# A change to a kernel

A Trainium2 kernel in raw Bass. Each change is traced through the code before it is run; then its result is given, and at the end why.

## The inputs

From the reference program:

~~~python
D_MODEL = 1024
BATCH = 1
SEQ = 256
DEPTH = 2
HEAD_DIM = 64
ATTN_Q_HEADS = D_MODEL // (2 * HEAD_DIM)
ATTN_KV_HEADS = max(1, ATTN_Q_HEADS // 4)
RET_HEADS = D_MODEL // (2 * HEAD_DIM)
ATTN_WIDTH = ATTN_Q_HEADS * HEAD_DIM
KV_WIDTH = ATTN_KV_HEADS * HEAD_DIM
RET_WIDTH = RET_HEADS * HEAD_DIM
MIX_WIDTH = ATTN_WIDTH + RET_WIDTH
IN_SPLITS = (ATTN_WIDTH,
             ATTN_WIDTH + KV_WIDTH,
             ATTN_WIDTH + 2 * KV_WIDTH,
             ATTN_WIDTH + 2 * KV_WIDTH + RET_WIDTH,
             ATTN_WIDTH + 2 * KV_WIDTH + 2 * RET_WIDTH,
             ATTN_WIDTH + 2 * KV_WIDTH + 3 * RET_WIDTH)
IN_WIDTH = ATTN_WIDTH + 2 * KV_WIDTH + 4 * RET_WIDTH
WINDOW = 128
ATTN_BLOCK = 128
RET_CHUNK = 128
ROPE_THETA = 10000.0
RET_THETA = 10000.0
D_FF = ((8 * D_MODEL // 3 + 127) // 128) * 128
LN_EPS = 1e-5
GN_EPS = 1e-6
DEEPNORM_ALPHA = (2 * DEPTH) ** 0.25
DEEPNORM_BETA = (8 * DEPTH) ** -0.25
A_HEADS = 6
A_NOPE = 64
A_ROPE = 32
A_V = 64
def setup_inputs(seed=0):
    out = dict(first_inputs(seed))
    for name, value in second_inputs(seed + 1).items():
        if name != "x":
            out[name + "_2"] = value
    return out
def setup_inputs(seed=0):
    import zlib
    import numpy as np
    out = dict(_drawn_inputs(seed))
    spreads = {}
    factors = {'attn_sinks': 8.0, 'b_ada_2': 5.918, 'q_norm_g_2': 8.0, 'kv_norm_g_2': 8.0}
    for name, (base, spread) in spreads.items():
        noise = np.random.default_rng([zlib.crc32(name.encode()), seed]).standard_normal(out[name].shape)
        drawn = base * np.exp(spread * noise) if base else spread * noise
        out[name] = __import__('jax').numpy.asarray(drawn.astype(out[name].dtype))
    for name, factor in factors.items():
        out[name] = (out[name] * factor).astype(out[name].dtype)
    return out
~~~

## The kernel

This version passes the check below. Parts that the changes do not touch are left out, as marked.

~~~python
import math
from contextlib import ExitStack
import numpy as np
import concourse.bass as bass
from concourse import mybir
F32 = mybir.dt.float32
F32R = mybir.dt.float32r
ALU = mybir.AluOpType
ACT = mybir.ActivationFunctionType
AX_X = mybir.AxisListType.X
P = 128
S = 256
TT = S // P
D = 1024
KT = D // P
HD = 64
DEPTH = 2
F = 2816
FU = 256
ROUNDS = F // FU
TAIL = 4
UNIT = KT * FU
HALF = 512
ALPHA = (2 * DEPTH) ** 0.25
LN_EPS = 1e-5
GN_EPS = 1e-6
RMS_EPS = 1e-6
NEG = -1e30
TAKEN = -3e38
TOPK = min(256, S // 4)
TOPK_PARTS = 4
A_TILE, B_TILE = 0, 1
ATTN1_HEADS, KV1_HEADS, RET_HEADS = 8, 2, 8
QA, KA, VA, QR, KR, VR, GR = 0, 512, 640, 768, 1280, 1792, 2304
IN1 = 2816
A_HEADS, A_NOPE, A_ROPE, B_HEADS, C_HEADS, IDX_HEADS = 6, 64, 32, 6, 4, 8
A_HD = A_NOPE + A_ROPE
CQ, CKV, KROPE, QB, KB, VB, QC, KC, VC, QI, KI, WI, GATE = (
    0, 768, 1024, 1056, 1440, 1824, 2208, 2464, 2720, 2976, 3488, 3552, 3560)
Q_LORA, KV_LORA = 768, 256
R_CQ, R_CKV = 0, 768
R_QA, R_VA = 0, 576
R_VB, R_KR, R_WI = 1024, 1408, 1440
R_VC = 1448
R_ROW = 1704
C_QI, C_KI, C_QKB, C_QKC = 0, 4, 5, 11
C_TILES = 15
MOD = 3 * D
MOD_CHUNKS = 16
MOD_STEPS = MOD_CHUNKS // 2
MOD_W = MOD // MOD_CHUNKS
STAGES = [("ffn", 0, 1), ("mix1", 0, 2), ("ffn", 0, 3), ("ffn", 1, 1), ("mix1", 1, 2), ("ffn", 1, 3),
          ("mix2", 0, 0), ("mix2", 1, 0)]
FIRST2, LAST = 6, 7
KIND = [k for k, _, _ in STAGES]
LAYER = [l for _, l, _ in STAGES]
STEPS = {"W": [(0, (0, 1, 2, 3)), (1, (0, 1)), (1, (2, 3))],
         "B": [(0, (0, 1, 2)), (1, (0, 1)), (1, (2,))],
         "A": [(0, (0, 1, 2)), (1, (0, 1)), (1, (2,))],
         "C": [(0, (0, 1)), (1, (0, 1))]}
RET_STEPS = [(0, 0), (0, 1), (1, 1)]
IDX_STEPS = [(0, (0, 1, 2, 3)), (1, (0, 1)), (1, (2, 3))]
GROUP_HEADS = {"W": 8, "A": 6, "B": 6, "C": 4}
GROUP_COL = {"W": 0, "A": 0, "B": 384, "C": 768}
YPARTS = {"mix1": [(0, 1, 2, 3), (4, 5, 6, 7)], "mix2": [(0, 1, 2), (3, 4, 5), (6, 7)]}
BLOCKS = {"mix1": {"KV": ([("KV", 0)], 0, 256, (4, 4), (0, 256)),
                   "QA": ([("QA", 0), ("QA", 1)], 0, 512, (5, 1), (0, 0)),
                   "QR": ([("QR", 0), ("QR", 1)], 0, 512, (0, 5), (0, 0)),
                   "KR": ([("KR", 0), ("KR", 1)], 0, 512, (4, 5), (0, 0)),
                   "VR": ([("VR", 0), ("VR", 1)], 0, 512, (4, 5), (0, 0)),
                   "GR": ([("GR", 0), ("GR", 1)], 0, 512, (4, 5), (0, 0))},
          "mix2": {"L0": ([("L0", 0), ("L0", 1)], 0, 512, (4, 0), (0, 0)),
                   "L1": ([("L1", 0), ("L1", 1)], 0, 512, (5, 1), (0, 0)),
                   "VBX": ([("VBX", 0), ("VBX", 1)], 0, 424, (5, 4), (0, 0)),
                   "UQ0": ([("UQ", 0)], 0, 288, (4, 5), (0, 0)),
                   "UQ1": ([("UQ", 1)], 0, 288, (4, 5), (0, 0)),
                   "UK": ([("UKV", 0)], 0, 384, (4, 5), (0, 0)),
                   "UV": ([("UKV", 0)], 384, 384, (4, 5), (0, 0)),
                   "VC": ([("VC", 0)], 0, 256, (4, 5), (0, 0))}}
TURNED = {("QB", 0): (4, C_QKB, 2), ("QB", 1): (5, C_QKB + 2, 2), ("QB", 2): (4, C_QKB + 4, 2),
          ("QI", 0): (5, C_QI, 2), ("QI", 1): (4, C_QI + 2, 2), ("KI", 0): (5, C_KI, 1),
          ("QC", 0): (4, C_QKC, 2), ("QC", 1): (5, C_QKC + 2, 2),
# ... lines 83 to 114 left out
FIRST_UNITS, FIRST_KS = 2, 4
def xt(s, i):
    return [("xt", s, i, h) for h in range(2)]
# ... lines 118 to 151 left out
def row(s, name, i):
    return [("row", s, name, i, h) for h in range(len(BLOCKS[KIND[s]][name][0]))]
# ... lines 154 to 191 left out
def listed(order, s):
    def part(w):
        return tuple(part(v) for v in w.split("/")) if "/" in w else int(w) if w.isdigit() else w
    jobs = []
    for w in order.split():
        to = s + (w[0] == "+")
        if to < len(KIND):
            kind, *rest = w.lstrip("+").split(":")
            jobs.append((kind, to, *(part(v) for v in rest)))
    return jobs
def mix1_jobs(s):
    return listed(MIX1_ORDER, s)
def mix2_jobs(s):
    return listed(MIX2_ORDER, s) + ([("gains", s + 1)] if s < LAST else [])
JOBS = []
# ... lines 207 to 222 left out
def columns_of(job):
    kind, s = job[:2]
    ks, width, _ = unit_shape(*unit_of(job))
    if kind == "row":
        return ks * BLOCKS[KIND[s]][job[2]][2]
    return ks * width * (2 if kind == "T" else 1)
def uses(jobs):
    units, first, last, streamed = [], {}, {}, [0]
    for j, job in enumerate(jobs):
        got = unit_of(job)
        if got is not None:
            if got not in first:
                first[got] = j
                units.append(got)
            last[got] = j
        streamed.append(streamed[-1] + (columns_of(job) if got is not None else 0))
    assert [last[u] for u in units] == sorted(last[u] for u in units), "units are given back in order"
    return units, first, last, streamed
SLOTS = 5
SPLIT_BEHIND = 5 * 1024
SBUF_FIRST, SLOTS_AT, SBUF_END = 8320, 9216, 229368
IDLE_START, IDLE_FIRST = 8, 4
def with_splits(jobs):
    units, first, last, streamed = uses(jobs)
    placed, places, at = set(jobs), [[] for _ in jobs], 0
# ... lines 248 to 261 left out
JOBS = with_splits(JOBS)
UNITS, FIRST_USE, LAST_USE, _ = uses(JOBS)
NUMBER = {u: n for n, u in enumerate(UNITS)}
for kind_ in ("hi", "lo"):
    assert [q[1:] for q in JOBS if q[0] == kind_] == [(*u, h) for u in UNITS[FIRST_UNITS:] for h in range(2)], "split in order"
SLOT = [n % SLOTS for n in range(len(UNITS))]
AFTER = [n - SLOTS if n >= SLOTS else None for n in range(len(UNITS))]
LANDINGS = []
for n_, u_ in enumerate(UNITS):
    before = [LANDINGS[m] for m in range(n_) if SLOT[m] == SLOT[n_]]
    LANDINGS.append((before[-1] if before else 0) + (16 * len(unit_shape(*u_)[2]) if n_ >= FIRST_UNITS else 0))
def gu_bank(s, r, i):
    return 4 + (r if s > 0 and r < 2 else i)
class Counts:
    def __init__(self):
        self.total, self.value = {}, {}
    def add(self, name, key, n=1):
        self.total[name] = self.total.get(name, 0) + n
        self.value[name, key] = self.total[name]
    def so_far(self, name):
        return self.total.get(name, 0)
COUNT = Counts()
TURN = {}
BANK_BEFORE = {}
SCORES_BEFORE = {}
STEP_BEFORE = {}
BUFFER, BUFFER_BEFORE = {}, {}
READ_BEFORE = {}
ENDS = {}
def turn_banks_of(job):
    kind, s = job[:2]
    return {"xt": ((job[-1] + (job[2] if s == 0 else 0)) % 2 if kind == "xt" else 0,), "ht": (0,), "spread": (1,), "tr": (0, 1), "turn": (0, 1),
            "trret": (job[-1] % 2,) if kind == "trret" else (), "trlat": (job[-1] % 2,) if kind == "trlat" else (),
            "trA": (job[-1] % 2,) if kind == "trA" else (),
            "ycols": ((job[2] + job[3]) % 2,) if kind == "ycols" and KIND[s] == "mix1" and job[3] == 1 else ()}.get(kind, ())
# ... lines 297 to 299 left out
    for j, job in enumerate(JOBS):
# ... lines 301 to 413 left out
at = COUNT.value
# ... lines 415 to 425 left out
        at = T1_DECAY + (h % 2 * 4 + h // 2) * 256
        tab1[:, at:at + 256] = np.where(col >= row, np.exp((col - row) * log_gamma[h]), 0.0) * HD ** -0.5
    pos = np.arange(S, dtype=np.float64)[:, None]
    def rotation(freqs):
        ang = (pos.astype(np.float32) * freqs.astype(np.float32)[None, :]).astype(np.float64)
        both = np.concatenate([np.cos(ang), np.sin(ang)], axis=1)
        return both.reshape(TT, P, -1).transpose(1, 0, 2).reshape(P, -1)
# ... lines 433 to 439 left out
        at = T2_B + (h % 2 * 3 + h // 2) * 256
        tab2[:, at:at + 256] = np.where(times > 0, log_times - slopes[h] * back, NEG)
    for h in range(C_HEADS):
        at = T2_C + (h % 2 * 2 + h // 2) * 256
        tab2[:, at:at + 256] = np.where(back >= 0, -slopes[B_HEADS + h] * back, NEG)
    tab2[:, T2_ROPE:T2] = rotation(10000.0 ** (-np.arange(0, A_ROPE, 2) / A_ROPE))
    return tab1.astype(np.float32), tab2.astype(np.float32), np.eye(P, dtype=np.float32)
def head_of(group, pair, half):
    return pair + 4 * half if group == "W" else 2 * pair + half
class Steps:
    def __init__(self, eng, sem, marks):
        self.eng, self.sem, self.marks, self.n = eng, sem, marks, 0
    def wait(self, instruction):
        instruction.then_inc(self.sem, 1)
        self.n += 1
        self.eng.wait_ge(self.sem, self.n)
    def settle(self):
        self.eng.sem_inc(self.marks, 1)
def build(nc, t, out):
    with ExitStack() as ctx:
        place = [SBUF_FIRST]
        def sb(name, shape, dt=F32, offset=None):
            size = 4 * math.prod(shape[1:])
            if offset is None:
                offset = place[0]
                place[0] += size
                assert place[0] <= SBUF_END, (name, place[0])
            return nc.alloc_sbuf_tensor_at(name, shape, dt, offset=offset), offset
        def sem(name):
            return ctx.enter_context(nc.semaphore(name))
# ... lines 470 to 476 left out
        y, _ = sb("y", [P, TT, D])
        col_hi, _ = sb("col_hi", [P, KT, S], F32R)
        col_lo, _ = sb("col_lo", [P, KT, S], F32R)
        lat_hi, lat_at = sb("lat_hi", [P, KT, S], F32R)
        lat_lo, _ = sb("lat_lo", [P, KT, S], F32R)
        arena, _ = sb("arena", [P, 10880])
        att, _ = sb("att", [P, 3, 2, HALF])
        table, _ = sb("table", [P, max(T1, T2)])
        ident, _ = sb("ident", [P, P])
        ones, _ = sb("ones", [P, P])
        norm_g, _ = sb("norm_g", [P, D])
        norm_b, _ = sb("norm_b", [P, D])
        mod, _ = sb("mod", [P, MOD])
        small, _ = sb("small", [P, 62])
        prob_t = att[:, 2, :, :]
        h_rows = att[:, 0:2, :, :].rearrange("p t a b -> p t (a b)")
        silu_rows = arena[:, 0:512].rearrange("p (a n) -> p a n", a=2)
        hidden = arena[:, 512:1536].rearrange("p (r t n) -> p r t n", r=2, t=TT)
        rows1 = arena[:, 0:TT * IN1].rearrange("p (t n) -> p t n", t=TT)
        o = TT * IN1
        q1_t = arena[:, o:o + 1024].rearrange("p (j s) -> p j s", j=4)
        k1_t = arena[:, o + 1024:o + 1280]
        qr_t = arena[:, o + 1280:o + 2304].rearrange("p (j s) -> p j s", j=4)
        kr_t = arena[:, o + 2304:o + 3328].rearrange("p (j s) -> p j s", j=4)
        rot_tmp = arena[:, o + 3328:o + 3840]
        square = arena[:, o + 3840:o + 4352]
        decayed = mod[:, :].rearrange("p (q f j s) -> p q f j s", q=3, f=2, j=4)
        rows2 = arena[:, 0:TT * R_ROW].rearrange("p (t n) -> p t n", t=TT)
        o = TT * R_ROW + KT * S
        cols2 = arena[:, o:o + C_TILES * S].rearrange("p (j s) -> p j s", j=C_TILES)
        ka = arena[:, o:o + TT * A_HEADS * A_HD].rearrange("p (t h d) -> p t h d", t=TT, h=A_HEADS)
        o += C_TILES * S
        idx_score = arena[:, o:o + 512].rearrange("p (t s) -> p t s", t=TT)
        not_taken = arena[:, o + 512:o + 1024].rearrange("p (t s) -> p t s", t=TT)
        rope_tmp = arena[:, o + 1024:o + 1536]
        gate_t = arena[:, TT * R_ROW:TT * R_ROW + KT * S].rearrange("p (k s) -> p k s", k=KT)
        lat_f, _ = sb("lat_rows", [P, 2, KT * S], F32, lat_at)
        qa_t = lat_f[:, 0, 0:A_HEADS * S].rearrange("p (h s) -> p h s", h=A_HEADS)
        ka_t = lat_f[:, 1, 0:A_HEADS * S].rearrange("p (h s) -> p h s", h=A_HEADS)
        lat_spare = lat_f[:, :, A_HEADS * S:KT * S]
        ada_w = mod[:, 0:KT * MOD_W].rearrange("p (k n) -> p k n", k=KT)
        ada_sum = mod[:, KT * MOD_W:(KT + 1) * MOD_W]
        ada_row = mod[0:1, (KT + 1) * MOD_W:(KT + 2) * MOD_W]
        ada_bias = mod[0:1, (KT + 2) * MOD_W:(KT + 3) * MOD_W]
        mod_rows = nc.dram_tensor("mod_rows", (DEPTH, MOD), F32, kind="Internal").ap()
        gain_gate = mod[:, 2 * D:3 * D]
        def shift_scale(s):
            return table[:, 0:2 * D] if s == FIRST2 else mod[:, 0:2 * D]
        room = [[few_first, 0], [small, 0]]
        def few(n):
            place_ = next(v for v in room if v[1] + n <= v[0].shape[1])
            place_[1] += n
            return place_[0][:, place_[1] - n:place_[1]]
        stats = few(TT * 12).rearrange("p (t a b) -> p t a b", t=TT, a=2)
        gn_sum = few(TT * 8).rearrange("p (t h) -> p t h", t=TT)
        gn_var = few(TT * 8).rearrange("p (t h) -> p t h", t=TT)
        gn_rstd = few(TT * 8).rearrange("p (t h) -> p t h", t=TT)
        lat_var = few(TT * 2).rearrange("p (t a) -> p t a", t=TT)
        lat_rstd = few(TT * 2).rearrange("p (t a) -> p t a", t=TT)
        row_max = few(TT * 8).rearrange("p (t h) -> p t h", t=TT)
        neg_max = {g: few(TT * 8).rearrange("p (t h) -> p t h", t=TT) for g in "ABC"}
        row_sum = {g: few(TT * 8).rearrange("p (t h) -> p t h", t=TT) for g in "ABC"}
        neg_max["W"], row_sum["W"] = neg_max["A"], row_sum["A"]
        row_inv = few(TT * 8).rearrange("p (t h) -> p t h", t=TT)
        sink_e = few(TT * 8).rearrange("p (t h) -> p t h", t=TT)
        sinks = few(8)
        top8 = few(8)
        idx_w = few(TT * 8).rearrange("p (t h) -> p t h", t=TT)
        c_raw = few(KT)
        c_silu = few(KT)
        minus_half = few(8)
        mean_var = few(TT * 2).rearrange("p (t a) -> p t a", t=TT)
        rstd = few(TT)
        ps = ctx.enter_context(nc.psum_tensor("ps", [P, 8, HALF], F32))
        landed = [sem(f"w_landed{j}") for j in range(SLOTS)]
        hi_ready, lo_ready, used = sem("w_hi_ready"), sem("w_lo_ready"), sem("w_used")
        turned, free = [sem("turned0"), sem("turned1")], [sem("free0"), sem("free1")]
        (group_done, silu_done, hidden_done, copied, hi_part, scores, score_free, maxed, probs, mixed, read_out,
         weighed, y_cols, ret_mixed, half_sum, var_ready, rstd_ready, h_ready, x_ready, y_ready, rope_done, rotated, idx_w_ready,
         idx_summed, rope_a_done, rope_k_done, squares, latent, folded, mod_summed, mod_row) = (
            sem(n) for n in ("group_done", "silu_done", "hidden_done", "copied", "hi_part", "scores", "score_free", "maxed",
                             "probs", "mixed", "read_out", "weighed", "y_cols", "ret_mixed", "half_sum", "var_ready", "rstd_ready",
# ... lines 559 to 564 left out
        params_in, sinks_in, gains_in, mod_in, gate_in, chunk_in, bias_in, mod_stored = (
            sem(n) for n in ("norm_params_landed", "sinks_landed", "latent_gains_landed", "shift_scale_landed",
                             "gate_landed", "ada_chunk_landed", "ada_bias_landed", "mod_stored"))
# ... lines 568 to 571 left out
        def half_of(tile, n, h):
            ks, width, _ = unit_shape(*UNITS[n])
            whole = tile[:, 0:ks * width].rearrange("p (k n) -> p k n", k=ks)
            if UNITS[n][1][0] in ("down", "out"):
                return whole[:, :, h * HALF:(h + 1) * HALF]
            return whole[:, h * ks // 2:(h + 1) * ks // 2, :]
        def bank(b, n=HALF):
            return ps[:, b, 0:n]
        def by_pair(tile, t_, group, pairs):
            if group == "W":
                v = tile[:, t_, :].rearrange("p (f j) -> p f j", f=2)
            else:
                v = tile[:, t_, :].rearrange("p (j f) -> p f j", f=2)
            return v[:, :, pairs[0]:pairs[-1] + 1]
        def sink_of(pairs):
            return sinks.rearrange("p (f j) -> p f j", f=2)[:, :, pairs[0]:pairs[-1] + 1]
        def sum_banks(s, i):
            return {("ffn", 0): 0, ("ffn", 1): 2}.get((KIND[s], i), (4, 0)[i])
        block = ctx.enter_context(nc.Block())
        @block.sync
        def _(sp):
            def x_load(i, h):
                cols = slice(h * HALF, (h + 1) * HALF)
                sp.dma_start(x[:, i, cols], t["x"][0, i * P:(i + 1) * P, cols]).then_inc(x_in[i][h], 16)
            def first_load(p):
                n, k = divmod(p, FIRST_KS)
                dst = raw[n][:, k * HALF:(k + 1) * HALF].rearrange("p (a f) -> p a f", a=2)
                row = n * HALF + k * P
                src = t["ffn1_w_gu"][0, row:row + P, :].rearrange("p (a f) -> p a f", a=2)[:, :, 0:FU]
                sp.dma_start(dst, src).then_inc(first_in[p], 16)
# ... lines 602 to 630 left out
            for i in range(TT):
                for hf in range(2):
                    cols = slice(hf * HALF, (hf + 1) * HALF)
                    sp.wait_ge(x_ready, at["x_ready", (LAST + 1, i, hf)])
                    sp.sem_inc(s_marks, 1)
                    sp.dma_start(out[0, i * P:(i + 1) * P, cols], x[:, i, cols]).then_inc(out_landed, 16)
            sp.wait_ge(out_landed, 2 * 16 * TT)
        @block.tensor
        def _(pe):
            in_tile = set()
            def three(dst, a_hi, a_lo, b_hi, b_lo, start, stop):
                pe.matmul(dst, a_hi, b_hi, start=start, stop=False)
                pe.matmul(dst, a_hi, b_lo, start=False, stop=False)
                return pe.matmul(dst, a_lo, b_hi, start=False, stop=stop)
            def keep_warm(times, b):
                for _ in range(times):
                    pe.matmul(bank(b, P), ones[:, :], ones[:, :], start=True, stop=True)
            def parts_of(n):
                ks, width, _ = unit_shape(*UNITS[n])
                return [w[SLOT[n]][:, 0:ks * width].rearrange("p (k n) -> p k n", k=ks) for w in (w_hi, w_lo)]
            def unit_ready(n, j, h):
                if FIRST_USE[UNITS[n]] == j and n >= FIRST_UNITS:
                    pe.wait_ge(lo_ready, 2 * (n - FIRST_UNITS) + h + 1)
            def tile_ready(s, i, hf):
                if (s, i, hf) not in in_tile:
                    in_tile.add((s, i, hf))
                    b, n = TURN["xt", s, i, hf][0]
                    pe.wait_ge(free[b], n + 1)
            def bank_ready(group):
                if BANK_BEFORE[group] is not None:
                    name, value = BANK_BEFORE[group]
                    pe.wait_ge({"hidden": hidden_done, "copied": copied}[name], value)
            def signal_end(last, n, j, group):
                if LAST_USE[UNITS[n]] == j:
                    last.then_inc(used, 1)
                elif group in ENDS:
                    last.then_inc(group_done, 1)
            def rows_by(n, j, group, i, dst, a_hi, a_lo, kts, cols, start, stop):
                hi, lo = parts_of(n)
                tok = slice(i * P, (i + 1) * P)
# ... lines 671 to 695 left out
            def turn(job, which, tiles):
                b, n = TURN[job][which]
                if n > 0:
                    pe.wait_ge(free[b], n)
                for src, c in tiles:
                    width = math.prod(src.shape[1:])
                    last = pe.transpose(ps[0:width, 6 + b, c:c + P], src, ident[:, :])
                last.then_inc(turned[b], 1)
            def turns_done(job):
                for b, n in TURN[job]:
                    pe.wait_ge(free[b], n + 1)
            def scores_free(job):
                if SCORES_BEFORE[job]:
                    pe.wait_ge(score_free, SCORES_BEFORE[job])
# ... lines 710 to 712 left out
            for j, job in enumerate(JOBS):
                kind, s = job[:2]
                got = unit_of(job)
                if got is not None:
                    n = NUMBER[got]
                    unit_ready(n, j, 0)
                if kind == "xt":
                    i, hf = job[2:]
                    src = h_rows if KIND[s] == "mix2" else x
                    if s == 0:
                        pe.wait_ge(x_in[i][hf], 16)
                    elif KIND[s] == "mix2":
                        pe.wait_ge(h_ready, at["h_ready", (s, i, hf)])
                    else:
                        pe.wait_ge(x_ready, at["x_ready", (s, i, hf)])
                    turn(job, 0, [(src[:, i, (4 * hf + k) * P:(4 * hf + k + 1) * P], k * P) for k in range(4)])
                elif kind == "gu":
                    r, i, h = job[2:]
                    if h == 0:
                        bank_ready((s, r, i))
                    b = gu_bank(s, r, i)
                    rows_by(n, j, (s, r, i), i, bank(b), col_hi, col_lo, range(4 * h, 4 * h + 4), slice(0, 512), h == 0, h == 1)
                elif kind == "ht":
                    r = job[2]
                    pe.wait_ge(hidden_done, at["hidden", (s, r, 1)])
                    turn(job, 0, [(hidden[:, r % 2, i, f * P:(f + 1) * P], f * S + i * P) for f in range(2) for i in range(TT)])
                elif kind == "spread":
                    b, m = TURN[job][0]
                    pe.wait_ge(mod_summed, at["modsum", ("modsum", s, job[2])])
                    pe.wait_ge(free[b], m)
                    pe.matmul(bank(7, MOD_W), ones[:, :], ada_sum, start=True, stop=True).then_inc(turned[b], 1)
                elif kind == "down":
                    r, i = job[2:]
                    turns_done(("ht", s, r))
                    q = 2 * (r % 4)
                    wide(n, j, s, ("down", r), i, lat_hi, lat_lo, (q, q + 1), r == 0, r == ROUNDS - 1)
                elif kind == "T":
                    name = got[1]
                    b, _, tiles = TURNED[name]
                    bank_ready((s, name, None))
                    hi, lo = parts_of(n)
                    for c in range(tiles):
                        for k in range(KT):
                            if c == 0 and k == KT // 2:
                                unit_ready(n, j, 1)
                            last = three(ps[:, b, c * S:(c + 1) * S], hi[:, k, c * P:(c + 1) * P], lo[:, k, c * P:(c + 1) * P],
                                         col_hi[:, k, :], col_lo[:, k, :], k == 0, k == KT - 1)
                    last.then_inc(used, 1)
                elif kind == "row":
                    name, i, h = job[2:]
                    units, c0, width, banks, places = BLOCKS[KIND[s]][name]
                    if h == 0:
                        bank_ready((s, name, i))
                    if name == "UQ0":
                        for hf in range(2):
                            turns_done(("trlat", s, i, hf))
                    ks = unit_shape(*got)[0]
                    src, first = {"UQ": (("lat"), 0), "UK": ("lat", 6), "UV": ("lat", 6)}.get(name[:2], ("col", ks * h))
                    a_hi, a_lo = (lat_hi, lat_lo) if src == "lat" else (col_hi, col_lo)
                    rows_by(n, j, (s, name, i), i, ps[:, banks[i], places[i]:places[i] + width], a_hi, a_lo,
                            range(first, first + ks), slice(c0, c0 + width), h == 0, h == len(units) - 1)
                elif kind == "tr":
# ... lines 775 to 917 left out
                    def ready(h):
                        if o_ == 0 and i == 0:
                            bank_ready((s, "out", 0, h))
                        if o_ == 0 and i == 1 and h == 0:
                            pe.wait_ge(score_free, SCORES_BEFORE[job])
                    wide(n, j, s, ("out", o_), i, lat_hi, lat_lo, (2 * o_, 2 * o_ + 1), o_ == 0, o_ == 3, ready)
        @block.scalar
        def _(act):
            def split(n, h):
                j = SLOT[n]
                if h == 0:
                    act.wait_ge(landed[j], LANDINGS[n])
                act.activation(half_of(w_hi[j], n, h), half_of(raw[j], n, h), ACT.Copy).then_inc(hi_ready, 1)
            def turn_wait(job, which=0):
                b, n = TURN[job][which]
                act.wait_ge(turned[b], n + 1)
                return b
            def turn_copy(job, dst, src_n, which=0, rows=P):
                b = turn_wait(job, which)
                act.activation(dst, ps[0:rows, 6 + b, 0:src_n], ACT.Copy).then_inc(free[b], 1)
            def group_end(group):
                name, value = ENDS[group]
                act.wait_ge(ends[name], value)
            def first_split(p):
                n, k = divmod(p, FIRST_KS)
                act.wait_ge(first_in[p], 16)
                piece = slice(k * HALF, (k + 1) * HALF)
                act.activation(w_hi[n][:, piece], raw[n][:, piece], ACT.Copy).then_inc(first_hi, 1)
            for j, job in enumerate(JOBS):
# ... lines 947 to 951 left out
                elif kind == "xt":
                    i, hf = job[2:]
                    b = turn_wait(job)
                    act.activation(col_hi[:, 4 * hf:4 * hf + 4, i * P:(i + 1) * P],
                                   bank(6 + b).rearrange("p (k s) -> p k s", k=4), ACT.Copy).then_inc(hi_part, 1)
                    if (s, i, hf) == (0, 1, 1):
                        act.wait_ge(c_in, 16)
# ... lines 959 to 972 left out
                elif kind == "T":
# ... lines 974 to 977 left out
                    act.activation(dst[:, first:first + tiles, :],
                                   bank(b, tiles * S).rearrange("p (t n) -> p t n", t=tiles), func).then_inc(copied, 1)
                elif kind == "row" and job[4] == len(BLOCKS[KIND[s]][job[2]][0]) - 1:
                    name, i, _ = job[2:]
# ... lines 982 to 1004 left out
                elif kind == "idx":
# ... lines 1006 to 1010 left out
                    else:
                        for b, n in TURN[("turn",) + before[1:]]:
                            act.wait_ge(turned[b], n + 1)
                    prob = att[:, BUFFER[job], :, :]
                    n = len(pairs) * (i + 1) * P
                    for half in range(2):
                        act.wait_ge(scores, SCORES_BEFORE[job] + half + 1)
                        act.activation(prob[:, half, 0:n], bank(half, n), ACT.Relu).then_inc(score_free, 1)
                elif kind == "score":
                    group, m = job[2:]
# ... lines 1021 to 1050 left out
                elif kind == "trlat":
                    i, hf = job[2:]
                    b = turn_wait(job)
                    act.activation(lat_hi[:, 4 * hf:4 * hf + 4, i * P:(i + 1) * P],
                                   bank(6 + b).rearrange("p (k s) -> p k s", k=4), ACT.Copy).then_inc(hi_part, 1)
                elif kind == "trA":
                    g = job[2]
# ... lines 1058 to 1061 left out
                elif kind == "attn":
                    i = job[2]
                    act.wait_ge(mixed, at["mixed", (s, "W", 2 * i)])
                    act.activation(y[:, i, 0:HALF], bank(2 + i), ACT.Copy).then_inc(read_out, 1)
                elif kind == "mix" and job[2] != "W" and job[3] in (0, len(STEPS[job[2]]) - 1):
                    group, m = job[2:]
                    i, c, n = STEPS[group][m][0], GROUP_COL[group], GROUP_HEADS[group] * HD
                    act.wait_ge(x_ready, at["x_ready", (s, i, 1)])
                    act.wait_ge(mixed, at["mixed", job[1:]])
                    act.activation(y[:, i, c:c + n], bank(2 + i, n), ACT.Copy).then_inc(read_out, 1)
                elif kind == "ycols":
                    i, part = job[2:]
                    tiles = YPARTS[KIND[s]][part]
                    if TURN[job]:
                        src = bank(6 + turn_wait(job), len(tiles) * P)
                    else:
                        src = y[:, i, tiles[0] * P:(tiles[-1] + 1) * P]
# ... lines 1079 to 1085 left out
        def _(dve):
            steps = Steps(dve, v_steps, v_marks)
            tt, stt, ts = dve.tensor_tensor, dve.scalar_tensor_tensor, dve.tensor_scalar
            def split(n, h):
                j = SLOT[n]
                dve.wait_ge(hi_ready, 2 * (n - FIRST_UNITS) + h + 1)
                tt(half_of(w_lo[j], n, h), half_of(raw[j], n, h), half_of(w_hi[j], n, h).bitcast(F32), ALU.subtract)\
                    .then_inc(lo_ready, 1)
            def first_split(p):
                n, k = divmod(p, FIRST_KS)
                dve.wait_ge(first_hi, p + 1)
                piece = slice(k * HALF, (k + 1) * HALF)
                tt(w_lo[n][:, piece], raw[n][:, piece], w_hi[n][:, piece].bitcast(F32), ALU.subtract).then_inc(first_lo, 1)
            def lo_part(key, src, hi, lo, b):
                dve.wait_ge(hi_part, at["hi_part", key])
                tt(lo, src, hi.bitcast(F32), ALU.subtract).then_inc(free[b], 1)
            def norm(s, i):
                name, value = ENDS["sums", s, i]
                b = sum_banks(s, i)
                halves = [slice(h * HALF, (h + 1) * HALF) for h in range(2)]
                for h, cols in enumerate(halves):
# ... lines 1107 to 1111 left out
                    if KIND[s] == "mix2":
                        if i == 0 and h == 0:
                            dve.wait_ge(gate_in, at["gateload", ("gateload", s)])
                        steps.wait(stt(y[:, i, cols], gain_gate[:, cols], 1.0, total, ALU.add, ALU.mult))
                        total = y[:, i, cols]
                    steps.wait(stt(y[:, i, cols], x[:, i, cols], ALPHA, total, ALU.mult, ALU.add))
                    last = dve.bn_stats(stats[:, i, h, :], y[:, i, cols])
                    if h == 1:
                        steps.wait(last)
                steps.settle()
                steps.wait(dve.bn_aggr(mean_var[:, i, :], stats[:, i, :, :]))
                ts(mean_var[:, i, 1:2], mean_var[:, i, 1:2], LN_EPS, None, ALU.add).then_inc(var_ready, 1)
                mu = mean_var[:, i, 0:1]
# ... lines 1125 to 1130 left out
                for cols in halves:
# ... lines 1132 to 1134 left out
                    else:
                        last = stt(y[:, i, cols], y[:, i, cols], mu, norm_g[:, cols], ALU.subtract, ALU.mult)
                steps.wait(last)
                dve.wait_ge(rstd_ready, at["rstd", ("norm", s, i)])
                for cols in halves:
# ... lines 1140 to 1142 left out
                    else:
                        stt(x[:, i, cols], y[:, i, cols], rstd[:, i:i + 1], norm_b[:, cols], ALU.mult, ALU.add)\
                            .then_inc(x_ready, 1)
            def rope(x1, x2, whole, sin, shape, cos_whole, tmp1, tmp2):
                tt(tmp1, x2, sin.to_broadcast(shape), ALU.mult)
                steps.wait(tt(tmp2, x1, sin.to_broadcast(shape), ALU.mult))
                steps.wait(tt(whole, whole, cos_whole, ALU.mult))
                tt(x1, x1, tmp1, ALU.subtract)
                return tt(x2, x2, tmp2, ALU.add)
            dve.memset(minus_half, -0.5).then_inc(const_ready, 1)
            dve.memset(ones[:, :], 1.0).then_inc(const_ready, 1)
            for j, job in enumerate(JOBS):
                kind, s = job[:2]
                if kind == "first":
                    first_split(job[2])
                elif kind == "lo":
                    split(NUMBER[job[1:3]], job[3])
                elif kind == "xt":
                    i, hf = job[2:]
                    tiles, toks = slice(4 * hf, 4 * hf + 4), slice(i * P, (i + 1) * P)
                    b = TURN[job][0][0]
                    lo_part(job, bank(6 + b).rearrange("p (k s) -> p k s", k=4), col_hi[:, tiles, toks],
                            col_lo[:, tiles, toks], b)
                elif kind == "gu" and job[4] == 1:
                    r, i, _ = job[2:]
                    nth = at["silu", (s, r, i)]
                    if r >= 2:
                        b, n = TURN["ht", s, r - 2][0]
                        dve.wait_ge(turned[b], n + 1)
                    dve.wait_ge(silu_done, nth)
                    stt(hidden[:, r % 2, i, :], silu_rows[:, nth % 2, :], 0.5, ps[:, gu_bank(s, r, i), FU:2 * FU],
                        ALU.mult, ALU.mult).then_inc(hidden_done, 1)
                elif kind == "ht":
                    q = 2 * (job[2] % 4)
                    b = TURN[job][0][0]
                    lo_part(job, bank(6 + b), lat_hi[:, q:q + 2, :].rearrange("p a b -> p (a b)"),
                            lat_lo[:, q:q + 2, :].rearrange("p a b -> p (a b)"), b)
                elif kind == "modsum":
                    if at["modsum", job] == 1:
                        dve.wait_ge(c_ready, 1)
                    dve.wait_ge(chunk_in, at["chunk_in", job])
                    steps.wait(ts(ada_sum, ada_w[:, 0, :], c_silu[:, 0:1], None, ALU.mult))
                    for k in range(1, KT):
                        last = stt(ada_sum, ada_w[:, k, :], c_silu[:, k:k + 1], ada_sum, ALU.mult, ALU.add)
                        if k < KT - 1:
                            steps.wait(last)
                    last.then_inc(mod_summed, 1)
                elif kind == "modrow":
                    b, n = TURN["spread", s, job[2]][0]
                    dve.wait_ge(bias_in, at["bias_in", ("modsum", s, job[2])])
                    dve.wait_ge(turned[b], n + 1)
                    tt(ada_row, ps[0:1, 7, 0:MOD_W], ada_bias, ALU.add).then_inc(mod_row, 1)
                    dve.wait_ge(mod_row, at["modrow", job])
                    dve.sem_inc(free[b], 1)
                elif kind == "norm":
                    norm(s, job[2])
                elif kind == "xlate":
                    i = job[2]
                    if i == 0:
                        dve.wait_ge(params_in, at["params_in", s - 1])
                    steps.wait(stt(y[:, i, :], y[:, i, :], mean_var[:, i, 0:1], norm_g[:, :], ALU.subtract, ALU.mult))
                    stt(x[:, i, :], y[:, i, :], rstd[:, i:i + 1], norm_b[:, :], ALU.mult, ALU.add).then_inc(x_ready, 1)
                elif kind == "rope":
                    i = job[2]
                    if s == 1 and i == 0:
                        dve.wait_ge(tables_in, 16)
                    dve.wait_ge(copied, max(at["copied", (s, "KV", i)], at["copied", (s, "QA", i)]))
                    heads = ATTN1_HEADS + KV1_HEADS
                    v = rows1[:, i, QA:VA].rearrange("p (h f d) -> p h f d", h=heads, f=2)
                    cos, sin = (table[:, T1_ROPE + 64 * i + c:T1_ROPE + 64 * i + c + 32] for c in (0, 32))
                    tmp = att[:, 2, :, 0:320].rearrange("p f (h d) -> p f h d", h=heads)
                    if i > 0:
                        dve.wait_ge(rope_done, at["rope", ("rope", s, i - 1)])
                    rope(v[:, :, 0, :], v[:, :, 1, :], v, sin.unsqueeze(1), [P, heads, 32],
                         cos.unsqueeze(1).unsqueeze(1).to_broadcast([P, heads, 2, 32]), tmp[:, 0, :, :], tmp[:, 1, :, :])\
                        .then_inc(rope_done, 1)
                elif kind == "rot":
                    what, i = job[2:]
                    dve.wait_ge(copied, at["copied", (s, what + "R", i)])
                    first = QR if what == "Q" else KR
                    v = rows1[:, i, first:first + 512].rearrange("p (h d f) -> p h d f", h=RET_HEADS, f=2)
                    cos, sin = (table[:, T1_RET + 64 * i + c:T1_RET + 64 * i + c + 32] for c in (0, 32))
# ... lines 1225 to 1230 left out
                elif kind == "fold":
# ... lines 1232 to 1237 left out
                    if s > FIRST2:
                        dve.wait_ge(copied, at["copied", (s - 1, "UV", 1)])
                    steps.wait(stt(spare, halves(scale2), 1.0, halves(norm_b[:, :]), ALU.add, ALU.mult))
                    tt(halves(shift2), halves(shift2), spare, ALU.add).then_inc(folded, 1)
                    stt(scale2, scale2, 1.0, norm_g[:, :], ALU.add, ALU.mult).then_inc(folded, 1)
                elif kind == "score":
# ... lines 1244 to 1251 left out
                    if before is not None and before[0] == "score":
                        for b, nth in TURN[("turn",) + before[1:]]:
                            dve.wait_ge(turned[b], nth + 1)
                    score = att[:, BUFFER[job], :, :]
                    scale = A_HD ** -0.5 if group == "A" else HD ** -0.5
# ... lines 1257 to 1271 left out
                    if group == "C":
                        steps.wait(last)
                    else:
                        dve.wait_ge(score_free, SCORES_BEFORE[job] + 2)
                    top = by_pair(row_max, i, group, pairs)
                    steps.wait(dve.tensor_reduce(top, score[:, :, 0:n * keys].rearrange("p f (j s) -> p f j s", j=n),
                                                 AX_X, ALU.max))
                    if group == "W":
                        steps.wait(tt(top, top, sink_of(pairs), ALU.max))
                    negative = by_pair(neg_max[group], i, group, pairs)
                    last = ts(negative, top, -1.0, None, ALU.mult)
                    if group == "W":
                        steps.wait(last)
                        last = tt(by_pair(sink_e, i, group, pairs), negative, sink_of(pairs), ALU.add)
                    last.then_inc(maxed, 1)
                elif kind == "weigh":
# ... lines 1288 to 1292 left out
                    if group == "W":
                        steps.wait(tt(total, total, by_pair(sink_e, i, group, pairs), ALU.add))
                    steps.wait(dve.reciprocal(inverse, total))
                    prob = att[:, BUFFER["score", s, group, m], :, 0:n * keys].rearrange("p f (j s) -> p f j s", j=n)
                    tt(prob, prob, inverse.unsqueeze(3).to_broadcast([P, 2, n, keys]), ALU.mult).then_inc(weighed, 1)
                elif kind == "ret":
                    q = job[2]
# ... lines 1300 to 1304 left out
                elif kind == "gn":
# ... lines 1306 to 1309 left out
                    dve.wait_ge(ret_mixed, at["ret_mixed", ("retmix", s, i)])
                    steps.wait(dve.tensor_reduce(gn_sum[:, i, :], o_, AX_X, ALU.add))
                    steps.wait(ts(gn_sum[:, i, :], gn_sum[:, i, :], 1.0 / HD, None, ALU.mult))
                    steps.wait(tt(yr, o_, spread(gn_sum[:, i, :]), ALU.subtract))
                    steps.wait(tt(sq, yr, yr, ALU.mult))
                    steps.wait(dve.tensor_reduce(gn_var[:, i, :], sq, AX_X, ALU.add))
                    ts(gn_var[:, i, :], gn_var[:, i, :], 1.0 / HD, GN_EPS, ALU.mult, ALU.add).then_inc(var_ready, 1)
                elif kind == "gnx":
                    i = job[2]
                    yr = y[:, i, HALF:D].rearrange("p (h d) -> p h d", h=8)
                    dve.wait_ge(rstd_ready, at["rstd", ("gn", s, i)])
                    steps.wait(tt(yr, yr, gn_rstd[:, i, :].unsqueeze(2).to_broadcast([P, 8, HD]), ALU.mult))
                    dve.wait_ge(copied, at["copied", (s, "GR", i)])
                    tt(y[:, i, HALF:D], y[:, i, HALF:D], rows1[:, i, GR:IN1], ALU.mult).then_inc(y_ready, 1)
                elif kind == "latent":
                    i = job[2]
# ... lines 1326 to 1346 left out
                elif kind == "idx":
# ... lines 1348 to 1353 left out
                    for half in range(2):
                        dve.wait_ge(score_free, SCORES_BEFORE[job] + half + 1)
                        prob = att[:, BUFFER[job], :, :]
                        for q, pair in enumerate(pairs):
# ... lines 1358 to 1360 left out
                            if (half, pair) != (1, pairs[-1]):
                                steps.wait(last)
                    last.then_inc(idx_summed, 1)
                elif kind == "topk":
# ... lines 1365 to 1369 left out
                    for _ in range(TOPK // 8 // TOPK_PARTS):
                        steps.settle()
                        steps.wait(dve.max(top8, cur))
                        steps.settle()
                        steps.wait(dve.match_replace(cur, top8, cur, TAKEN))
                    if part == TOPK_PARTS - 1:
                        steps.wait(ts(not_taken[:, i, 0:keys], cur, TAKEN / 2, NEG, ALU.is_gt, ALU.mult))
                elif kind == "ropeA":
                    i = job[2]
# ... lines 1379 to 1388 left out
                elif kind == "ropeK":
# ... lines 1390 to 1393 left out
                    tmp = rope_tmp[:, 256 + 32 * i:288 + 32 * i]
                    steps.wait(rope(k[:, 0, :], k[:, 1, :], k, sin, [P, 16], cos.unsqueeze(1).to_broadcast([P, 2, 16]),
                                    tmp[:, 0:16], tmp[:, 16:32]))
                    dve.tensor_copy(ka[:, i, :, A_NOPE:A_HD], rows2[:, i, R_KR:R_KR + A_ROPE].unsqueeze(1)
                                    .to_broadcast([P, A_HEADS, A_ROPE])).then_inc(rope_k_done, 1)
                elif kind == "gate":
# ... lines 1400 to 1403 left out
                    dve.wait_ge(copied, max(at["copied", (s, ("G", k // 2), None)] for k in tiles))
                    tt(v, v, gate_t[:, tiles[0]:tiles[-1] + 1, i * P:(i + 1) * P], ALU.mult).then_inc(y_ready, 1)
                elif kind == "ycols":
                    i, part = job[2:]
# ... lines 1408 to 1418 left out
        def _(pool):
            steps = Steps(pool, g_steps, g_marks)
            def chunk(s, c):
                l, first = LAYER[s], 0 if STAGES[s][2] == 1 else MOD_STEPS
                cols = slice((c + first) * MOD_W, (c + first + 1) * MOD_W)
                return l, cols
            def chunk_load(s, c):
                l, cols = chunk(s, c)
                steps.settle()
                pool.dma_start(ada_w, t["w_ada_2"][l, :, cols].rearrange("(k p) n -> p k n", p=P)).then_inc(chunk_in, 16)
            def bias_load(s, c):
                l, cols = chunk(s, c)
                pool.dma_start(ada_bias, t["b_ada_2"][l, cols].partition_broadcast(1)).then_inc(bias_in, 16)
            pool.wait_ge(const_ready, 2)
            pool.dma_start(c_raw, t["c_2"][0].rearrange("(k p) -> p k", p=P), allow_slow_non_contiguous=True).then_inc(c_in, 16)
            for j, job in enumerate(JOBS):
                kind, s = job[:2]
                if kind == "params":
                    if s > 0:
                        pool.wait_ge(x_ready, at["x_ready", (s, 1, 1)])
                    else:
                        pool.wait_ge(lo_ready, 8)
                    steps.settle()
                    l = LAYER[s]
                    g, b = (t["ln_g_2"], t["ln_b_2"]) if KIND[s] == "mix2" else (t[f"ln{STAGES[s][2]}_g"], t[f"ln{STAGES[s][2]}_b"])
                    pool.dma_start(norm_g[:, :], g[l].partition_broadcast(P)).then_inc(params_in, 16)
                    pool.dma_start(norm_b[:, :], b[l].partition_broadcast(P)).then_inc(params_in, 16)
                    if KIND[s] == "mix1":
                        pool.dma_start(sinks, t["attn_sinks"][l].partition_broadcast(P)).then_inc(sinks_in, 16)
                    if KIND[s] == "ffn":
                        chunk_load(s, 0)
                        bias_load(s, 0)
                    if s == 0:
                        pool.dma_start(table[:, 0:T1], t["table1"]).then_inc(tables_in, 16)
                elif kind == "table2" and s == FIRST2:
                    pool.wait_ge(h_ready, at["h_ready", (s, 1, 1)])
                    steps.settle()
                    pool.dma_start(table[:, 0:T2], t["table2"]).then_inc(tables_in, 16)
                elif kind == "modrow":
                    c = job[2]
                    l, cols = chunk(s, c)
                    if c + 1 < MOD_STEPS:
                        pool.wait_ge(mod_summed, at["modsum", ("modsum", s, c)])
                        chunk_load(s, c + 1)
                    pool.wait_ge(mod_row, at["modrow", job])
                    steps.settle()
                    pool.dma_start(mod_rows[l, cols].partition_broadcast(1), ada_row).then_inc(mod_stored, 16)
                    pool.wait_ge(mod_stored, at["mod_stored", job])
                    steps.settle()
                    if c + 1 < MOD_STEPS:
                        bias_load(s, c + 1)
                elif kind == "norm":
                    i = job[2]
                    pool.wait_ge(var_ready, at["var", job])
                    pool.tensor_tensor(rstd[:, i:i + 1], mean_var[:, i, 1:2], minus_half[:, 0:1], ALU.pow).then_inc(rstd_ready, 1)
                elif kind == "gn":
                    i = job[2]
                    pool.wait_ge(var_ready, at["var", job])
                    pool.tensor_tensor(gn_rstd[:, i, :], gn_var[:, i, :], minus_half, ALU.pow).then_inc(rstd_ready, 1)
                elif kind == "latent":
                    i = job[2]
                    pool.wait_ge(var_ready, at["var", job])
                    pool.tensor_tensor(lat_rstd[:, i, :], lat_var[:, i, :], minus_half[:, 0:2], ALU.pow).then_inc(rstd_ready, 1)
                elif kind == "modload":
                    if s > FIRST2:
                        pool.wait_ge(h_ready, at["h_ready", (s - 1, 1, 1)])
                    steps.settle()
                    pool.dma_start(shift_scale(s), mod_rows[LAYER[s], 0:2 * D].partition_broadcast(P)).then_inc(mod_in, 16)
                elif kind == "gains":
                    steps.settle()
                    pool.dma_start(gain_gate[:, 0:Q_LORA], t["q_norm_g_2"][LAYER[s]].partition_broadcast(P)).then_inc(gains_in, 16)
                    pool.dma_start(gain_gate[:, Q_LORA:D], t["kv_norm_g_2"][LAYER[s]].partition_broadcast(P)).then_inc(gains_in, 16)
                elif kind == "gateload":
                    pool.wait_ge(latent, at["latent", ("latent", s, 1)])
                    steps.settle()
                    pool.dma_start(gain_gate, mod_rows[LAYER[s], 2 * D:MOD].partition_broadcast(P)).then_inc(gate_in, 16)
def kernel(**inputs):
    import concourse.bacc as bacc
    from concourse.bass_utils import run_bass_kernel_spmd
    nc = bacc.Bacc("TRN2", target_bir_lowering=False, num_devices=1, dynamic_dma_scratch_size=8192)
    arrays = {f"in_{k}": np.ascontiguousarray(v) for k, v in inputs.items()}
    for name, table in zip(("table1", "table2", "ident"), shape_tables()):
        arrays[f"in_{name}"] = table
    t = {k[3:]: nc.dram_tensor(k, v.shape, mybir.dt.from_np(v.dtype), kind="ExternalInput").ap()
         for k, v in arrays.items()}
    out = nc.dram_tensor("out_0", (1, S, D), F32, kind="ExternalOutput").ap()
# ... lines 1505 to 1508 left out
~~~

## The check

Each version is built for the chip and then run in the instruction-level simulator with its race detector on. The run must end, and the outputs must be finite and agree with the reference within bounds. A version can fail by a data race, a semaphore race, a deadlock, NaN or inf, wrong values, a read of memory that it has not written, or a refusal by the build. The simulator fills memory that was never written with NaN and refuses most reads of bytes that still belong to an earlier tile.

## Change 1, to the kernel above

~~~diff
--- before.py
+++ after.py
@@ -49,6 +49,7 @@
 MOD_CHUNKS = 16
 MOD_STEPS = MOD_CHUNKS // 2
 MOD_W = MOD // MOD_CHUNKS
+MOD_Q = MOD_W // 4
 STAGES = [("ffn", 0, 1), ("mix1", 0, 2), ("ffn", 0, 3), ("ffn", 1, 1), ("mix1", 1, 2), ("ffn", 1, 3),
           ("mix2", 0, 0), ("mix2", 1, 0)]
 FIRST2, LAST = 6, 7
@@ -516,7 +517,7 @@
         lat_spare = lat_f[:, :, A_HEADS * S:KT * S]
         ada_w = mod[:, 0:KT * MOD_W].rearrange("p (k n) -> p k n", k=KT)
         ada_sum = mod[:, KT * MOD_W:(KT + 1) * MOD_W]
-        ada_row = mod[0:1, (KT + 1) * MOD_W:(KT + 2) * MOD_W]
+        ada_rows = mod[:, (KT + 1) * MOD_W:(KT + 1) * MOD_W + MOD_Q]
         ada_bias = mod[0:1, (KT + 2) * MOD_W:(KT + 3) * MOD_W]
         mod_rows = nc.dram_tensor("mod_rows", (DEPTH, MOD), F32, kind="Internal").ap()
         gain_gate = mod[:, 2 * D:3 * D]
@@ -740,7 +741,10 @@
                     b, m = TURN[job][0]
                     pe.wait_ge(mod_summed, at["modsum", ("modsum", s, job[2])])
                     pe.wait_ge(free[b], m)
-                    pe.matmul(bank(7, MOD_W), ones[:, :], ada_sum, start=True, stop=True).then_inc(turned[b], 1)
+                    for g in range(4):
+                        last = pe.matmul(ps[32 * g:32 * g + 32, 7, 0:MOD_Q], ones[:, 0:32], ada_sum[:, g * MOD_Q:(g + 1) * MOD_Q],
+                                         start=True, stop=True)
+                    last.then_inc(turned[b], 1)
                 elif kind == "down":
                     r, i = job[2:]
                     turns_done(("ht", s, r))
@@ -1181,7 +1185,9 @@
                     if at["modsum", job] == 1:
                         dve.wait_ge(c_ready, 1)
                     dve.wait_ge(chunk_in, at["chunk_in", job])
+                    dve.wait_ge(bias_in, at["bias_in", job])
                     steps.wait(ts(ada_sum, ada_w[:, 0, :], c_silu[:, 0:1], None, ALU.mult))
+                    steps.wait(tt(ada_sum[0:1, :], ada_sum[0:1, :], ada_bias, ALU.add))
                     for k in range(1, KT):
                         last = stt(ada_sum, ada_w[:, k, :], c_silu[:, k:k + 1], ada_sum, ALU.mult, ALU.add)
                         if k < KT - 1:
@@ -1189,9 +1195,8 @@
                     last.then_inc(mod_summed, 1)
                 elif kind == "modrow":
                     b, n = TURN["spread", s, job[2]][0]
-                    dve.wait_ge(bias_in, at["bias_in", ("modsum", s, job[2])])
                     dve.wait_ge(turned[b], n + 1)
-                    tt(ada_row, ps[0:1, 7, 0:MOD_W], ada_bias, ALU.add).then_inc(mod_row, 1)
+                    dve.tensor_copy(ada_rows, ps[:, 7, 0:MOD_Q]).then_inc(mod_row, 1)
                     dve.wait_ge(mod_row, at["modrow", job])
                     dve.sem_inc(free[b], 1)
                 elif kind == "norm":
@@ -1460,13 +1465,12 @@
                     if c + 1 < MOD_STEPS:
                         pool.wait_ge(mod_summed, at["modsum", ("modsum", s, c)])
                         chunk_load(s, c + 1)
+                        bias_load(s, c + 1)
                     pool.wait_ge(mod_row, at["modrow", job])
                     steps.settle()
-                    pool.dma_start(mod_rows[l, cols].partition_broadcast(1), ada_row).then_inc(mod_stored, 16)
+                    pool.dma_start(mod_rows[l, cols].rearrange("(g n) -> g n", g=4), ada_rows[0:P:32, :]).then_inc(mod_stored, 16)
                     pool.wait_ge(mod_stored, at["mod_stored", job])
                     steps.settle()
-                    if c + 1 < MOD_STEPS:
-                        bias_load(s, c + 1)
                 elif kind == "norm":
                     i = job[2]
                     pool.wait_ge(var_ready, at["var", job])
~~~

### Trace

1. The diff, hunk by hunk.
   - `MOD_Q = MOD_W // 4` is a new constant: MOD_W = 3072 // 16 = 192, so MOD_Q = 48.
   - `ada_row` (partition 0, 192 columns) becomes `ada_rows` (128 partitions, 48 columns of `mod`).
   - PE `spread`: one matmul into bank 7 becomes four, each into one 32-partition group, columns 0:48. `turned[b]` rises on the last.
   - DVE `modsum`: a wait on `bias_in` and an add of `ada_bias` into row 0 of `ada_sum`.
   - DVE `modrow`: the `bias_in` wait is removed, and the add becomes a copy from bank 7 to `ada_rows`.
   - Pool `modrow`: `bias_load(s, c + 1)` moves ahead of the `mod_row` wait, the store and the `mod_stored` wait. The store's source is `ada_rows[0:P:32, :]`.

2. Placement in `mod`. `ada_w` holds columns 0 to 1535, `ada_sum` 1536 to 1727, `ada_rows` 1728 to 1775, `ada_bias` 1920 to 2111 on partition 0. Nothing overlaps. No allocation grows, and no printed line still uses the old name `ada_row`.

3. Is the new matmul legal? `ones[:, 0:32]` is K=128, M=32. `ada_sum[:, 48g:48g+48]` is K=128, N=48. The outputs start at partitions 0, 32, 64 and 96. The Trainium skill's TensorE page gives the output's start partition as the column tile, at exactly these values. All four use the full set of rows, so these are different column tiles, not different row tiles. Its PSUM page puts the region that a first matmul clears at bank × quadrant, so the four starts do not touch one another. Each output has 48 fp32 = 192 bytes in bank 7. Legal.

4. Does one increment cover four matmuls? The increment sits on g=3. The TensorE page states that matmuls complete in program order, tiles included, so `turned[b]` covers g=0..2. The DVE copy reads `ps[:, 7, 0:48]` on 128 partitions, and 4 × 32 = 128 partitions were written. No unwritten byte is read.

5. Values. Group g holds the partition sum of columns 48g to 48g+47, repeated on 32 partitions. The strided source takes partitions 0, 32, 64 and 96. The destination, 192 elements split as (4, 48), puts group g at 48g, which is the right layout. The stride is in dim 0 of a DMA pattern, so no later dim steps partitions, and the compute engines' rule of one row per step does not govern a DMA.

6. Is the bias counted once? DVE writes w0·c0 into `ada_sum` and waits. It adds the bias on partition 0 only and waits, then accumulates k=1..7. The ones matmul sums over partitions, so the bias enters once. The last `stt` increments `mod_summed`. Its neighbours are separated by `steps.wait`, so the same-engine read of fresh bytes is covered.

7. Is `ada_bias` overwritten while it is read? Load c+1 is issued after `pool.wait_ge(mod_summed, ...)` for c. That increment follows the completed add, because `steps.wait` lies between. For c=0, `params` calls `chunk_load` and `bias_load`, and DVE waits for `bias_in` under the key ("modsum", s, 0), the same key the old line used. By the time load c+1 starts, DVE has waited for load c in full, so two bias DMAs do not share the semaphore in flight. This closes.

8. Now the moved load as an ordering edge. Which line keeps DVE from overwriting the staging row of chunk c while the store of chunk c reads it? In the old code Pool ran:
   - `mod_row` wait for c, then the store of c with `.then_inc(mod_stored, 16)`,
   - `pool.wait_ge(mod_stored, ...)`,
   - `bias_load(s, c + 1)`.

   DVE's `modrow` for c+1 then ran `dve.wait_ge(bias_in, ...)` before writing `ada_row`. The chain was store c landed, bias c+1 issued, bias c+1 landed, write c+1.

9. The same for c=0 to 1 in the new code. Pool waits for `mod_summed` of 0, issues chunk 1 and bias 1, waits for `mod_row` of 0, issues store 0 from `ada_rows`, and waits for `mod_stored`. DVE `modsum` 1 needs chunk 1 and bias 1, both issued ahead of store 0. It raises `mod_summed`. PE `spread` 1 needs that and `free[b]`, which DVE raises itself after copy 0. PE raises `turned[b]`. DVE `modrow` 1 waits only for `turned[b]` and then runs `dve.tensor_copy(ada_rows, ...)`. No link of this chain starts at store 0's completion.

10. Could another wait supply the missing link? `mod_stored` is waited for on Pool, and the printed DVE code has no wait on it. Pool's later instructions stay behind it, but the next one that DVE consumes is chunk 2 or bias 2, needed by `modsum` 2 and not by `modrow` 1. `dve.wait_ge(mod_row, ...)` covers only DVE's own copy. The `gu` and `ht` waits of an ffn stage are on `silu_done`, `turned` and `hi_part`, from ACT and PE. `rstd_ready` comes from Pool only in norm work, and the ffn norms use the stage's finished sums. The job order is left out, so the exact spacing in rounds is not visible, but the printed semaphores carry no edge from the store.

11. Does the same queue help? Chunk 1 and bias 1 go out before store 0, so their landing says nothing about it. The DMA page also says that DMAs of one engine are not ordered for completion; only the full semaphore increment is. Partitions 0, 32, 64 and 96 of columns 1728 to 1775 are read by store 0 and written by copy 1. These are the same bytes.

12. Middle and last trips. For c=3 the pattern repeats: bias 4 and chunk 4 precede store 3, and copy 4 is free of it. For c=7 there is no next load, and the next ffn chunk comes after `params` on Pool, which follows the `mod_stored` wait of 7. So each ffn stage has seven exposed pairs, c=0..6.

13. Wider footprint. `ada_rows` now covers partitions 1 to 127 of columns 1728 to 1775, bytes that `decayed` uses in mix1. Copy c waits for `turned` from a later PE instruction, so PE's earlier reads of `decayed` are behind it. A later `modload` into `mod` follows Pool's own wait for `mod_stored`. Both close.

14. Deadlock: the loads only moved earlier, and each wait's producer still precedes it. Arithmetic and shapes hold. What remains is the write-after-read pair of steps 8 to 11. The store will often be finished in time, but nothing orders it, and a race detector judges the order. The forecast is a data race on `ada_rows` between the Pool-issued store of chunk c and DVE's copy of chunk c+1.

Verdict before the run: it fails with a data race (chance of passing: 7 in 100).

### Result

The version failed with a data race.

~~~text
RaceCondition: Single-core race (core 0)
WRITE(mod_78) without proper synchronization with prior op READ(mod_78) that updates mod_stored to 16, but this WRITE only waited on mod_stored >= 0. The prior op is SDMA packets on SWDGE queue 0 (qPoolDynamic) engines 0,1,2,3 (#8 on engine 0).
Prior Instruction I-14041 :  PL DMACopy out=[dt.float32@mod_rows_set:[[48, 4], [1, 48]]] in=[dt.float32@mod_78_set+1728:[[98304, 4], [1, 48]]] queue=qPoolDynamic mode=Copy oob_is_err=True cce_op=AluOpType.bypass single_packet=False ant_dge_precooked=False  update:S[mod_stored]+=16
Current Instruction I-10800 : DVE TensorCopy wait:S[turned1]>=4 out=[dt.float32@mod_78_set+1728:[[3072, 128], [1, 48]]] in=[dt.float32@ps_set+3584:[[4096, 128], [1, 48]]]  update:S[mod_row]++1
~~~

## Trying a fix

Steps 8 to 11 found it: I-14041 is the store that reads `ada_rows` (mod_78+1728) and raises `mod_stored` to 16; I-10800, DVE's next copy, waits on `turned1` but on `mod_stored` >= 0. DVE itself must wait for that store, which keeps the bias load early.

~~~diff
--- before.py
+++ after.py
@@ -1197,4 +1197,6 @@
                     b, n = TURN["spread", s, job[2]][0]
                     dve.wait_ge(turned[b], n + 1)
+                    if job[2] > 0:
+                        dve.wait_ge(mod_stored, at["mod_stored", job] - 16)
                     dve.tensor_copy(ada_rows, ps[:, 7, 0:MOD_Q]).then_inc(mod_row, 1)
                     dve.wait_ge(mod_row, at["modrow", job])
~~~

Copy c+1 now follows the full landing of store c. Store c needs only DVE's earlier `mod_row`, so no cycle arises, and store c+1 follows the new wait. Chunk 0 of a stage is ordered through Pool's own wait and the chunk load. The count rests on one increment of 16 per `modrow`, which the printed Pool code shows. A later fault in the mix1 use of `mod` could still be hidden; the risk looks small. Chance of passing: 89 in 100.

The patched version passed the check.

The run confirms that the DVE wait removes the race; it was not run on a chip. The patch cures the fault, and gives up the overlap of store c with copy c+1 and the DVE work behind it. Alternating two staging areas, in free columns 1776 to 1919, would loosen that. "DVE itself must wait" is too strict: a wait on the store by an engine whose signal copy c+1 needs would order the pair too. "Store c needs only DVE's earlier `mod_row`" leaves out that Pool also passes `pool.wait_ge(mod_summed, ...)` first for c < 7. DVE raises that before `mod_row` of c, so there is still no cycle. How `at` counts stores is left out.

## Why change 1 failed

The deciding rule comes from the Trainium skill's DMA page: a DMA's data has landed once its full completion increment has arrived; here no wait of DVE took that in for the store, either directly or passed on by another wait. Before the change, `bias_load(s, c + 1)` stood behind the `mod_stored` wait and so carried the store's completion to DVE. A chip could be harmed too: a late read would put the next chunk's values into the earlier chunk's columns of `mod_rows`. That is not run.

The trace in hindsight. The forecast was right, with the right cause. Steps 8 and 9 decided it, and they hold. The source stride of 98304 is 32 rows of 3072, with column 1728, as steps 2 and 5 place it. Step 10 rested partly on the left-out job order, since a Pool-to-DVE edge such as `rstd_ready` depends on it; the message settles that none covered this pair. Step 12's seven pairs per ffn stage agree with c=0 to 6, but only the first is reported. The four matmuls, the bias added in `modsum` and the early bias load stand in the patched version, which passed.

To carry over. When a load is hoisted above a store and its completion wait, list every consumer that waited on that load, and check whether the load's semaphore also carried the store's completion to whoever rewrites the store's source.
